# Two-layer hybrid forward pass: pooling-convolution mixer followed by sink attention

A Trainium2 kernel in Tile, and a series of changes to it. Each change is traced through the code, then its result is given.

Layer 0 walks six token chunks: `prep` loads, normalises and transposes rows into operands, `mixers` runs twelve `pair` calls per chunk, and `outproj` adds the residual and writes `x1d` and `x1s` in DRAM. Float32 operands are split into a high and a low F32R part, and TensorE sums three products per block in PSUM, which ScalarE and VectorE evacuate. During chunks 2 to 5, `conv_load`, `conv_split` and `conv_store` also pass 56 granules of layer-1 weights through `cv` tiles, which share the two "x" slots of `xp1` with the `xt` tiles of `prep`, into the DRAM tiles `wq`. Layer 1 reads `x1d` and, through `load_w`, `wq`, and computes the gated attention. The scheduler derives the waits from tile accesses and slots, while the Python lists `todo`, `loaded` and `parted` decide which granule each call handles.

## The inputs

The reference program's inputs, by name, type and shape:

~~~text
x_prompt: float32 [1, 4096, 1024]
x_sample: float32 [8, 1, 1024]
state_pool: float32 [1, 8, 15, 512]
state_conv: float32 [1, 8, 2, 512]
cache_k: float32 [1, 8, 128, 4, 64]
cache_v: float32 [1, 8, 128, 4, 64]
norm_g: float32 [2, 1024]
w_in_even: float32 [1, 1024, 3072]
pool_w: float32 [1, 4, 128, 128]
pool_scale: float32 [1, 512]
conv_w: float32 [1, 3, 512]
w_out_even: float32 [1, 1024, 1024]
w_in_odd: float32 [1, 1024, 2560]
q_norm_g: float32 [1, 64]
k_norm_g: float32 [1, 64]
attn_sinks: float32 [1, 16]
w_out_odd: float32 [1, 1024, 1024]
~~~

## The kernel

This version passes the check below. Parts that the changes do not touch are left out, as marked.

~~~python
from contextlib import ExitStack
import concourse.bass as bass
import concourse.tile as tile
from concourse import mybir
from concourse.masks import make_identity
from concourse._compat import with_exitstack
F32 = mybir.dt.float32
F32R = mybir.dt.float32r
U8 = mybir.dt.uint8
AF = mybir.ActivationFunctionType
ALU = mybir.AluOpType
AX = mybir.AxisListType
PSUM = bass.MemoryType.PSUM
DRAM = bass.MemoryType.DRAM
P = 128
D = 1024
KT = D // P
SEQ = 4096
NB = SEQ // P
NS = 8
EPS = 1e-6
NH = 16
NKV = 4
HD = 64
CB = 4
NCH = NB // CB
S_AT = NCH - 1
NEG = -1e30
L0_CHUNKS = [(0, 384)] + [(384 + 768 * i, 768) for i in range(4)] + [(3456, 640)]
X2 = 3
KC = 4
FZ = 2
AHEAD = 3
LEAD = 8
T_AT = (1, 3, 4, 5, 9, 11, 12, 14)
XL_LEAD, XN_LEAD, NORM_LAG = 18, 8, 4
Q0_AT, Q1_AT = (1, 4, 6, 11), (2, 4, 8, 14)
K_AT, KT_AT = (1, 5, 10, 11), (4, 9, 12, 14)
Y_STEP = 3
EARLY = 8
PACE = (0.75, 0.9, 0.8, 1.0, 1.05)
PACE0 = (1.05, 0.95, 0.95)
PACE7 = (1.0, 1.0, 1.1, 0.95)
PROBS, OUT = 2, 3
ORDER = "op-0-q1-"
SB = 3
@with_exitstack
def hybrid_kernel(
    ctx: ExitStack,
    tc: tile.TileContext,
    x_prompt, x_sample, state_pool, state_conv, cache_k, cache_v, norm_g, w_in_even, pool_w,
    pool_scale, conv_w, w_out_even, w_in_odd, q_norm_g, k_norm_g, attn_sinks, w_out_odd, rope_cs,
    y_prompt, y_sample, npool_p, npool_s, nconv_p, nconv_s, nk_p, nv_p, nk_s, nv_s,
):
    nc = tc.nc
    act, dve, pool, pe, sp = nc.scalar, nc.vector, nc.gpsimd, nc.tensor, nc.sync
    def f(ap):
        return ap.bitcast(F32)
    def acopy(out, in_):
        return act.activation(out, in_, AF.Copy)
    def sub(out, a, b):
        return dve.tensor_tensor(out=out, in0=a, in1=b, op=ALU.subtract)
    def add(out, a, b):
        return dve.tensor_tensor(out=out, in0=a, in1=b, op=ALU.add)
    def mul(out, a, b):
        return dve.tensor_tensor(out=out, in0=a, in1=b, op=ALU.mult)
    def split(hi, lo, src):
        acopy(hi, src)
        sub(lo, src, f(hi))
    xp_flat = x_prompt.rearrange("a t d -> (a t) d")
    yp_flat = y_prompt.rearrange("a t d -> (a t) d")
    xs_flat = x_sample.rearrange("b a d -> (b a) d")
    ys_flat = y_sample.rearrange("b a d -> (b a) d")
    cst = ctx.enter_context(tc.tile_pool(name="cst", bufs=1))
    dram = ctx.enter_context(tc.tile_pool(name="dram", bufs=1, space=DRAM))
    x1d = [dram.tile([P, D], F32, tag=f"x1_{i}", name=f"x1_{i}") for i in range(NB)]
    ident = cst.tile([P, P], F32, tag="ident", name="ident")
    make_identity(nc, ident)
    mh = cst.tile([P, 8], F32, tag="mh", name="mh")
    pool.memset(mh, -0.5)
    x1s = dram.tile([NS, D], F32, tag="x1s", name="x1s")
    gt = cst.tile([P, 2, KT], F32, tag="gt", name="gt")[:, 0]
    with nc.allow_non_contiguous_dma(reason="per-channel gains"):
        sp.dma_start(gt, norm_g[1].rearrange("(k p) -> p k", p=P))
    w_in1 = w_in_odd[0].rearrange("(k p) e -> p k e", p=P)
    w_out1 = w_out_odd[0].rearrange("(k p) e -> p k e", p=P)
    def cols(w, c0):
        return [(w, c0, k) for k in range(KT)]
    def z_cols(pairs):
        return [("z", zp, k2) for zp in pairs for k2 in range(4)]
    def granule(key):
        kind, c, k = key
        if kind == "z":
            e0 = 1536 + c * 256
            return w_in1[:, 2 * k:2 * k + 2, e0:e0 + 256], [2 * k, 2 * k + 1]
        if kind == "in":
            return w_in1[:, k, c:c + 512], [k]
        return w_out1[:, k, c:c + 512], []
    wq = {key: dram.tile([P, 2, 512], F32, tag=f"wq{i}", name=f"wq{i}") for i, key in enumerate(
        z_cols(range(4)) + cols("in", 0) + cols("in", 1024) + cols("in", 512) + cols("out", 0)
        + cols("out", 512))}
    NOSYNC = mybir.DependencyInfo(mybir.DependencyClass.NoSync, mybir.DependencyReason.DATA)
    order = []
    def rstd(ssq, n, w, scale, eps, sm, tag):
        t = sm.tile([P, w], F32, tag=f"{tag}t", name=f"{tag}t")
        r = sm.tile([P, w], F32, tag=f"{tag}r", name=f"{tag}r")
        i = pool.tensor_scalar(out=t[:n], in0=ssq, scalar1=scale, scalar2=eps, op0=ALU.mult,
                               op1=ALU.add)
        if 0 < len(order) < 6:
            tc.add_manual_dep(i.ins, order[-1].ins.name, NOSYNC, reason="one chain after another")
        order.append(pool.tensor_tensor(out=r[:n], in0=t[:n], in1=mh[:n, :w], op=ALU.pow))
        return r
    def bcast_rows(row, n):
        return row.partition_broadcast(n)
    def normed(xt, ht, n, gb, sm, junk=None):
        ss = sm.tile([P, 1], F32, tag="ss", name="ss")
        if junk is None:
            act.activation(ht[:n], xt[:n], AF.Square, accum_out=ss[:n])
        else:
            act.activation(junk, xt.rearrange("p (k c) -> p k c", c=P), AF.Square, accum_out=ss)
        r = rstd(ss[:n], n, 1, 1.0 / D, EPS, sm, "rn")
        dve.scalar_tensor_tensor(out=ht[:n], in0=xt[:n], scalar=r[:n, 0:1], in1=gb[:n],
                                 op0=ALU.mult, op1=ALU.mult)
    def to_channels(ht, tr_pool, hh, hl, c0):
        for half in range(2):
            tr = tr_pool.tile([P, 4, P], F32, tag="tr", name="tr")
            for k in range(4):
                kt = 4 * half + k
                pe.transpose(tr[:, k, :], ht[:, kt * P:(kt + 1) * P], ident)
            ks = slice(4 * half, 4 * half + 4)
            split(hh[:, ks, c0:c0 + P], hl[:, ks, c0:c0 + P], tr)
    def samples_to_channels(ht, tr_pool, tag="tr"):
        tr = tr_pool.tile([P, 4, P], F32, tag=tag, name="trs")
        v = tr.rearrange("p a b -> p (a b)")[:, :KT * NS].rearrange("p (k s) -> p k s", s=NS)
        for kt in range(KT):
            pe.transpose(v[:, kt, :], ht[:NS, kt * P:(kt + 1) * P], ident[:NS, :NS])
        return v
    with ExitStack() as l1:
        wp = l1.enter_context(tc.tile_pool(name="wp1", bufs=1))
        hp = l1.enter_context(tc.tile_pool(name="hp1", bufs=1))
        yp = l1.enter_context(tc.tile_pool(name="yp1", bufs=1))
        xp = l1.enter_context(tc.tile_pool(name="xp1", bufs=2))
        tp = l1.enter_context(tc.tile_pool(name="tp1", bufs=2))
        sm = l1.enter_context(tc.tile_pool(name="sm1", bufs=3))
        c1 = l1.enter_context(tc.tile_pool(name="c1", bufs=1))
        pb = l1.enter_context(tc.tile_pool(name="pb1", bufs=6, space=PSUM))
        pt = l1.enter_context(tc.tile_pool(name="pt1", bufs=2, space=PSUM))
        w_in = w_in_even[0].rearrange("(k p) e -> p k e", p=P)
        w_out = w_out_even[0].rearrange("(k p) e -> p k e", p=P)
        wsc = [dram.tile([P, 4, 4, P], F32, tag=f"wsc{i}", name=f"wsc{i}") for i in range(12)]
        AT = {"A11": (0, 0), "A12": (0, 1), "S2": (1, 0), "S1": (1, 1), "S3": (2, 0), "S4": (2, 1),
              "A22": (3, 0)}
        gb = c1.tile([P, D], F32, tag="gb", name="gb")
        pwl = c1.tile([P, 4, P], F32R, tag="pwl", name="pwl")
        pwh = c1.tile([P, 4, P], F32R, tag="pwh", name="pwh")
        psc = c1.tile([P, 4], F32, tag="psc", name="psc")
        cw = c1.tile([P, 3, 4], F32, tag="cw", name="cw")
        rc = c1.tile([P, 16], F32, tag="rc", name="rc")
        ucar = c1.tile([P, 4, 15], F32, tag="ucar", name="ucar")
        vcar = c1.tile([P, 4, 2], F32, tag="vcar", name="vcar")
        stp = c1.tile([P, 4, NS, 16], F32, tag="stp", name="stp")
        stc = c1.tile([P, 4, NS, 3], F32, tag="stc", name="stc")
        def parts(raw, eng=None):
            wh = wp.tile([P, 2, 4, P], F32R, tag="wh", name="wh", bufs=3)
            wl = wp.tile([P, 2, 4, P], F32R, tag="wl", name="wl", bufs=3)
            n = raw.shape[1]
            acopy(wh[:, :n], raw)
            (eng or dve).tensor_tensor(out=wl[:, :n], in0=raw, in1=f(wh[:, :n]), op=ALU.subtract)
            return wh, wl
        def raw_tile(name="wr"):
            return wp.tile([P, 2, 4, P], F32, tag="wr", name=name, bufs=3)
        def load_block(eb):
            raw = raw_tile()
            sp.dma_start(raw.rearrange("p a k e -> p (a k) e"), w_in[:, :, eb * P:(eb + 1) * P])
            return raw
        first_w = []
        def block_parts(eb, odd):
            return parts(first_w.pop(0) if first_w else load_block(eb), pool if odd else None)
        BLOCKS = [b for g in range(4) for b in ((g, 4 + g), (12 + g, 16 + g), (20 + g, 8 + g))]
        summed = []
        def make_sums(pair):
            ra, rb = (load_block(e) for e in BLOCKS[pair])
            s12, s34 = (xp.tile([P, 2, 4, P], F32, tag="x", name=n, bufs=2) for n in ("s12", "s34"))
            pool.tensor_tensor(out=s12[:, 1], in0=rb[:, 0], in1=rb[:, 1], op=ALU.add)
            pool.tensor_tensor(out=s12[:, 0], in0=s12[:, 1], in1=ra[:, 0], op=ALU.subtract)
            pool.tensor_tensor(out=s34[:, 0], in0=ra[:, 0], in1=rb[:, 0], op=ALU.subtract)
            pool.tensor_tensor(out=s34[:, 1], in0=ra[:, 1], in1=s12[:, 0], op=ALU.subtract)
            summed.append((ra, rb, s12, s34))
        def operands(ci, pair):
            if ci > 1:
                out = [parts(load_block(BLOCKS[pair][0]))]
                for i in range(2):
                    raw = raw_tile()
                    sp.dma_start(raw, wsc[pair][:, 2 * i:2 * i + 2])
                    out.append(parts(raw))
                raw = raw_tile()
                e0 = BLOCKS[pair][1] * P
                sp.dma_start(raw[:, 0], w_in[:, 4:8, e0:e0 + P])
                out.append(parts(raw[:, 0:1]))
                return out
            if not summed:
                make_sums(pair)
            ra, rb, s12, s34 = summed.pop()
            out = [parts(ra), parts(s12), parts(s34), parts(rb[:, 1:2])]
            sp.dma_start(wsc[pair][:, 0:2], s12)
            sp.dma_start(wsc[pair][:, 2:4], s34)
            if pair + 1 < len(BLOCKS):
                make_sums(pair + 1)
            return out
        todo = list(wq)
        loaded, parted = [], []
        def conv_load():
            if todo:
                key = todo.pop(0)
                t = xp.tile([P, 2, 512], F32R, tag="x", name="cv", bufs=2)
                raw = f(t[:, 1])
                src, gains = granule(key)
                act.dma_start(raw.rearrange("p (k e) -> p k e", k=2) if len(gains) > 1 else raw, src)
                loaded.append((key, t, gains))
        def conv_split():
            if loaded:
                key, t, gains = loaded.pop(0)
                raw = f(t[:, 1])
                if not gains:
                    split(t[:, 0], t[:, 1], raw)
                w = 512 // max(len(gains), 1)
                for i, kt in enumerate(gains):
                    c = slice(i * w, i * w + w)
                    act.activation(t[:, 0, c], raw[:, c], AF.Copy, scale=gt[:, kt:kt + 1])
                    dve.scalar_tensor_tensor(out=t[:, 1, c], in0=raw[:, c],
                                             scalar=gt[:, kt:kt + 1], in1=f(t[:, 0, c]),
                                             op0=ALU.mult, op1=ALU.subtract)
                parted.append((key, t))
        def conv_store():
            if parted:
                key, t = parted.pop(0)
                sp.dma_start(wq[key], f(t))
        def load_out(src):
            raw = wp.tile([P, 2, 512], F32, tag="wr", name="wro", bufs=3)
            sp.dma_start(raw, src)
            wh = wp.tile([P, 2, 512], F32R, tag="wh", name="who", bufs=3)
            wl = wp.tile([P, 2, 512], F32R, tag="wl", name="wlo", bufs=3)
            split(wh, wl, raw)
            return wh, wl
        def setup():
            pw = tp.tile([P, 4, P], F32, tag="b12", name="pw", bufs=1)
            sp.dma_start(pw, pool_w[0].rearrange("g c e -> c g e"))
            split(pwh, pwl, pw)
            with nc.allow_non_contiguous_dma(reason="small per-channel vectors"):
                sp.dma_start(psc, pool_scale[0].rearrange("(g p) -> p g", p=P))
                sp.dma_start(cw, conv_w[0].rearrange("k (g p) -> p k g", p=P))
# ... lines 252 to 255 left out
        def setup_sample():
            sp_raw = tp.tile([P, 512], F32, tag="b12", name="sp_raw", bufs=1)
            sp.dma_start(sp_raw[:120], state_pool[0].rearrange("b r c -> (b r) c"))
            trp = pt.tile([P, 4, P], F32, tag="tr", name="tr")
# ... lines 260 to 263 left out
            sc_raw = tp.tile([P, 512], F32, tag="b12", name="sc_raw", bufs=1)
            sp.dma_start(sc_raw[:16], state_conv[0].rearrange("b r c -> (b r) c"))
            trc = pt.tile([P, 4, P], F32, tag="tr", name="tr")
# ... lines 267 to 272 left out
        def x_norm0(xt, n, junk):
            ss = sm.tile([P, 1], F32, tag="ss", name="ss")
            act.activation(junk[:n], xt[:n].rearrange("p (k c) -> p k c", c=junk.shape[-1]),
                           AF.Square, accum_out=ss[:n])
            r = rstd(ss[:n], n, 1, 1.0 / D, EPS, sm, "rn")
            dve.scalar_tensor_tensor(out=xt[:n], in0=xt[:n], scalar=r[:n, 0:1], in1=gb[:n],
                                     op0=ALU.mult, op1=ALU.mult)
        def prep0():
            n = L0_CHUNKS[0][1]
            both = [yp.tile([P, KT, 2 * n], F32R, tag=t, name=f"{t}0") for t in ("yh", "yl")]
# ... lines 283 to 289 left out
        def prep(ci):
# ... lines 291 to 293 left out
            N = n // 2 + (NS // 2 if last else 0)
            bh = hp.tile([P, 3, 4, N], F32R, tag="bh", name="bh")
            bl = hp.tile([P, 3, 4, N], F32R, tag="bl", name="bl")
            th = hp.tile([P, 4, 4, N], F32R, tag="th", name="th")
            tl = hp.tile([P, 4, 4, N], F32R, tag="tl", name="tl")
            yield bh, bl, th, tl
            def operand_cols(c0, w, quad):
                cs = slice(c0, c0 + w)
                def temp(tag, bufs):
                    return tp.tile([P, 4, P], F32, tag=tag, name=tag, bufs=bufs)[:, :, :w]
                def part(i, t):
                    split(th[:, i, :, cs], tl[:, i, :, cs], t)
# ... lines 306 to 325 left out
            for i in range(np2):
                xs = []
                m = min(P, n // 2 - i * P)
                for j in (1, 0):
                    xt = xp.tile([P, D], F32, tag="x", name="xt", bufs=2)
# ... lines 331 to 336 left out
                def quad(k, j):
                    tr = pt.tile([P, 4, P], F32, tag="tr", name="tr")[:, :, :m]
                    for q in range(4):
                        kt = 4 * k + q
                        pe.transpose(tr[:, q, :], xs[j][:m, kt * P:(kt + 1) * P], ident[:m, :m])
                    return tr
# ... lines 343 to 345 left out
            if last:
                xs1 = xp.tile([P, D], F32, tag="x", name="xs1", bufs=2)
                sp.dma_start(xs1[:NS], xs_flat)
                sj = xp.tile([P, KT, P], F32, tag="x", name="sj", bufs=2)
# ... lines 350 to 354 left out
        def mixers(ci, X, yh, yl, side=iter(())):
            t0, n = L0_CHUNKS[ci]
            plain = ci == 0
            last = ci == len(L0_CHUNKS) - 1
            NP = 1 if plain else 2
            L = n // NP
            hs = NS // 2 if last else 0
            w = WX = L + hs
            if plain:
                hh, hl = X
            else:
                bh, bl, th, tl = X
                B = {"B11": (bh, bl, 0), "B21": (bh, bl, 1), "B22": (bh, bl, 2), "T1": (th, tl, 0),
                     "T2": (th, tl, 1), "T3": (th, tl, 2), "T4": (th, tl, 3)}
            def bank(name):
                return pb.tile([P, 512], F32, tag="b", name=name)[:, :w]
            def pair(i, blocks, out11, out12, out22, mid=None):
                if plain:
                    for e in range(2):
                        wh, wl = block_parts(blocks[e], e == 1)
                        ps = bank("ps")
                        for kt in range(KT):
                            for k, (u_, v_) in enumerate(((wh, hh), (wh, hl), (wl, hh))):
                                pe.matmul(ps, lhsT=u_[:, kt // 4, kt % 4, :], rhs=v_[:, kt, :],
                                          start=kt == 0 and k == 0, stop=kt == KT - 1 and k == 2)
                        if e == 0:
                            out11(ps, None)
                            if mid is not None:
                                mid()
                    return ps
                gr = operands(ci, i)
                if ci > 1:
                    conv_split()
                    conv_load()
                def mm(ps, a, b, start=False):
                    gi, at = AT[a]
                    wh, wl = gr[gi]
                    xh, xl, o = B[b]
                    for kt in range(4):
                        for i, (u_, v_) in enumerate(((wh, xh), (wh, xl), (wl, xh))):
                            pe.matmul(ps, lhsT=u_[:, at, kt, :], rhs=v_[:, o, kt, :],
                                      start=start and kt == 0 and i == 0, stop=kt == 3 and i == 2,
                                      skip_group_check=True)
                def kept(ps, name):
                    t = tp.tile([P, WX], F32, tag="cp", name=name, bufs=2)[:, :w]
                    acopy(t, ps)
                    return t
# ... lines 402 to 404 left out
                y = bank("py")
                mm(y, "A12", "B21", start=True)
                out11(y, p1)
                if mid is not None:
                    mid()
                if ci > 1 and i in (5, 11):
                    conv_store()
                    conv_split()
                    conv_load()
# ... lines 414 to 418 left out
                mm(x, "S3", "T3")
# ... lines 420 to 423 left out
                if ci > 1:
                    conv_store()
                return x
            def plus(out, a, b):
                if b is None:
                    acopy(out, a)
                else:
                    add(out, a, b)
            def put_y(kt, pi, fn):
                y = tp.tile([P, WX], F32, tag="dy", name="y")
                fn(y)
                put_split(kt, pi, y)
            def put_split(kt, pi, y):
                for o, i, m in ((pi * L, 0, L), (n + pi * hs, L, hs)):
                    if m:
                        split(yh[:, kt, o:o + m], yl[:, kt, o:o + m], y[:, i:i + m])
            for g in range(4):
                win = 2 << g
                us = [tp.tile([P, 15 + WX], F32, tag="uv", name="u") for _ in range(NP)]
                zs = [tp.tile([P, WX], F32, tag="z", name="za") for _ in range(NP)]
                def into_u(pi):
                    def fn(a, b):
                        plus(us[pi][:, 15:15 + L], a[:, :L], b if b is None else b[:, :L])
                        if hs:
                            add(stp[:, g, pi * hs:pi * hs + hs, 15], a[:, L:w], b[:, L:w])
                    return fn
                def pooled(pi):
# ... lines 451 to 454 left out
                    for s in range(g + 1):
                        st = 1 << s
                        nx = tp.tile([P, 15 + WX], F32, tag="sum", name="nx", bufs=2)
# ... lines 458 to 460 left out
                    d = tp.tile([P, WX], F32, tag="dy", name="d")
                    dve.scalar_tensor_tensor(out=d[:, :L], in0=cur[:, 15:15 + L], scalar=1.0 / win,
                                             in1=u[:, 15:15 + L], op0=ALU.mult, op1=ALU.subtract)
                    if ci == 0 and pi == 0:
                        k = win - 1
                        hd = sm.tile([P, 16], F32, tag="hd", name="hd")
                        mul(hd[:, :k], cur[:, 15:15 + k], rc[:, :k])
                        sub(d[:, :k], hd[:, :k], u[:, 15:15 + k])
                    if hs:
                        b0, b1 = pi * hs, pi * hs + hs
                        smp = sm.tile([P, NS], F32, tag="smp", name="smp")
# ... lines 472 to 476 left out
                    dh = tp.tile([P, WX], F32R, tag="dh", name="dh")
                    dl = tp.tile([P, WX], F32R, tag="dl", name="dl")
                    split(dh, dl, d)
                    return dh, dl
                def into(t):
                    return lambda a, b: plus(t, a, b)
                def silu_(t, src):
                    act.activation(t, src, AF.Silu)
                def out_z2(a, b):
                    add(zs[1], a, b)
                    silu_(zs[1], zs[1])
# ... lines 488 to 500 left out
                cs_ = [tp.tile([P, WX], F32, tag="c", name="c") for _ in range(NP)]
                vs = [tp.tile([P, 15 + WX], F32, tag="uv", name="vv") for _ in range(NP)]
                def out_v2(a, b):
                    add(vs[1][:, 2:2 + w], a, b)
                c21 = pair(3 * g + 1, (12 + g, 16 + g), into(cs_[0]), into(cs_[-1]), out_v2, linear)
                ts_ = []
                for pi in range(NP):
# ... lines 508 to 514 left out
                    t = tp.tile([P, WX], F32, tag="dl", name="t")
# ... lines 516 to 530 left out
                def gated(pi):
                    def fn(a, b):
                        z = tp.tile([P, WX], F32, tag="z", name="zb")
                        if b is None:
                            silu_(z, a)
                        else:
                            add(z, a, b)
                            silu_(z, z)
                        mul(ts_[pi], ts_[pi], z)
                    return fn
                ys = [None]
                def out_b2(a, b):
                    ys[0] = tp.tile([P, WX], F32, tag="dy", name="yb2")
                    add(ys[0], a, b)
# ... lines 545 to 551 left out
            def tails(src, n_rows, dst):
                tr = pt.tile([P, 4, P], F32, tag="tr", name="trt")
                for g in range(4):
                    pe.transpose(tr[:n_rows, g, :], src(g), ident)
                o = tp.tile([P, 512], F32, tag="b12", name="tail", bufs=1)
                acopy(o[:n_rows], tr[:n_rows].rearrange("p a b -> p (a b)"))
                sp.dma_start(dst, o[:n_rows])
# ... lines 559 to 563 left out
        def outproj(ci, yh, yl, ysk=None):
            t0, n = L0_CHUNKS[ci]
            if ysk is not None:
                pool.memset(f(ysk), 0.0)
                dve.tensor_copy(ysk[:, :, 0:NS], f(yh[:, :, n:n + NS]))
                dve.tensor_copy(ysk[:, :, 32:40], f(yl[:, :, n:n + NS]))
            nt = n // P
            def residual(i, cs_, xr=None):
                if xr is None:
                    xr = xp.tile([P, 512], F32, tag="xr", name="xr", bufs=2)
                sp.dma_start(xr, xp_flat[t0 + i * P:t0 + (i + 1) * P, cs_])
                return xr
            for half in range(2):
                cs_ = slice(half * 512, half * 512 + 512)
                acc = [pb.tile([P, 512], F32, tag="b", name="pso") for _ in range(nt)]
                res = None
                pss = pt.tile([P, 512], F32, tag="tr", name="pss") if ysk is not None else None
                for q in range(4):
                    wh, wl = load_out(w_out[:, 2 * q:2 * q + 2, cs_])
                    if q == 3 and ysk is not None:
                        xs = xp.tile([P, 512], F32, tag="xr", name="xs", bufs=2)
                        sp.dma_start(xs[:NS], xs_flat[:, cs_])
                        two = [xp.tile([P, 2, 512], F32, tag="x", name="xr4", bufs=2)
                               for _ in range(2)]
                        res = [residual(i, cs_, two[i // 2][:, i % 2] if i < 4 else None)
                               for i in range(nt)]
                    for i in range(nt):
                        ts_ = slice(i * P, (i + 1) * P)
                        for e in range(2):
                            kt = 2 * q + e
                            pe.matmul(acc[i], lhsT=yh[:, kt, ts_], rhs=wh[:, e, :],
                                      start=kt == 0, stop=False)
                            pe.matmul(acc[i], lhsT=yl[:, kt, ts_], rhs=wh[:, e, :],
                                      start=False, stop=False)
                            pe.matmul(acc[i], lhsT=yh[:, kt, ts_], rhs=wl[:, e, :],
                                      start=False, stop=kt == KT - 1)
                    if ysk is not None:
                        for e in range(2):
                            kt = 2 * q + e
                            pe.matmul(pss[:40], lhsT=ysk[:, kt, :], rhs=wh[:, e, :],
                                      start=kt == 0, stop=False)
                            pe.matmul(pss[:40], lhsT=ysk[:, kt, :], rhs=wl[:, e, :],
                                      start=False, stop=kt == KT - 1)
                if ysk is not None:
                    lo8 = tp.tile([P, 512], F32, tag="b12", name="lo8", bufs=1)
                    acopy(lo8[:NS], pss[32:40])
                    add(lo8[:NS], pss[0:NS], lo8[:NS])
                    add(xs[:NS], xs[:NS], lo8[:NS])
                    sp.dma_start(x1s[:, cs_], xs[:NS])
                for i in range(nt):
                    xr = res[i] if res else residual(i, cs_)
                    add(xr, acc[i], xr)
                    sp.dma_start(x1d[t0 // P + i][:, cs_], xr)
        early = []
        for i in range(3):
            if i < 2:
                xt = xp.tile([P, D], F32, tag="x", name="xe", bufs=2)
            else:
                xt = wp.tile([P, D], F32, tag="wr", name="xw", bufs=3)
            sp.dma_start(xt, xp_flat[i * P:(i + 1) * P, :])
            early.append(xt)
            if i == 0:
                sp.dma_start(gb, norm_g[0].partition_broadcast(P))
                first_w.append(load_block(0))
        first_w.append(load_block(4))
        hh, hl, yh0, yl0 = prep0()
        setup()
# ... lines 631 to 635 left out
        for ci in range(1, len(L0_CHUNKS)):
            n = L0_CHUNKS[ci][1]
            last = ci + 1 == len(L0_CHUNKS)
            yh, yl = (yp.tile([P, KT, n + (NS + 40 if last else 0)], F32R, tag=t, name=t)
                      for t in ("yh", "yl"))
            mixers(ci, nxt, yh, yl)
            if not last:
                side = prep(ci + 1)
                nxt = next(side)
                for _ in side:
                    pass
            if last:
                conv_split()
                conv_store()
            outproj(ci, yh, yl, yh[:, :, n + NS:] if last else None)
    DEBUG = globals().get("DEBUG_L1")
    if DEBUG:
        for i in range(NB):
            sp.dma_start(yp_flat[i * P:(i + 1) * P, :], x1d[i])
        sp.dma_start(ys_flat, x1s)
        return
    wp = ctx.enter_context(tc.tile_pool(name="wp2", bufs=1))
    kp = ctx.enter_context(tc.tile_pool(name="kp2", bufs=1))
    kh = kp.tile([P, NKV, CB + 1, P], F32R, tag="kh", name="kh")
    kl = kp.tile([P, NKV, CB + 1, P], F32R, tag="kl", name="kl")
    xp = ctx.enter_context(tc.tile_pool(name="xp2", bufs=1))
    hp = ctx.enter_context(tc.tile_pool(name="hp2", bufs=1))
    rp = ctx.enter_context(tc.tile_pool(name="rp2", bufs=2))
    tp = ctx.enter_context(tc.tile_pool(name="tp2", bufs=1))
    sm = ctx.enter_context(tc.tile_pool(name="sm2", bufs=3))
    c2 = ctx.enter_context(tc.tile_pool(name="c2", bufs=1))
    pb = ctx.enter_context(tc.tile_pool(name="pb2", bufs=4, space=PSUM))
    pso = ctx.enter_context(tc.tile_pool(name="pso", bufs=2, space=PSUM))
    pt = ctx.enter_context(tc.tile_pool(name="pt2", bufs=2, space=PSUM))
    X = {}
    def x_load(c, i):
        xt = xp.tile([P, D], F32, tag="x", name="xt2", bufs=X2)
        sp.dma_start(xt, x1d[c * CB + i])
        X[c, i] = xt
    for i in range(X2):
        x_load(0, i)
    gq = c2.tile([P, 4, HD], F32, tag="gq", name="gq")
    for i, src in enumerate((q_norm_g[0], k_norm_g[0])):
        sp.dma_start(gq[:, 2 * i, :], src.partition_broadcast(P))
        sp.dma_start(gq[:, 2 * i + 1, 0:32], src[32:64].partition_broadcast(P))
        sp.dma_start(gq[:, 2 * i + 1, 32:64], src[0:32].partition_broadcast(P))
    sink = c2.tile([P, NH + 8], F32, tag="sink", name="sink")[:, :NH]
    sp.dma_start(sink, attn_sinks[0].partition_broadcast(P))
    nsink = c2.tile([P, NH], F32, tag="nsink", name="nsink")
    dve.tensor_scalar(out=nsink, in0=sink, scalar1=-1.0, scalar2=None, op0=ALU.mult)
    pmask = c2.tile([P, P], U8, tag="pmask", name="pmask")
    ones = tp.tile([P, P], F32, tag="s", name="ones", bufs=SB)
# ... lines 688 to 691 left out
    neg = hp.tile([P, 1], F32, tag="neg", name="neg", bufs=1)
    pool.memset(neg, NEG)
    vt = c2.tile([P, CB + 1, NKV, P], F32R, tag="vt", name="vt")
# ... lines 695 to 697 left out
    def load_w(key):
        t = wp.tile([P, 2, 512], F32R, tag="w", name="w2", bufs=6)
        C["load"] = sp.dma_start(f(t), wq[key])
        if key[0] == "z":
            return tuple(t[:, i].rearrange("p (k e) -> p k e", k=2) for i in range(2))
        return t[:, 0], t[:, 1]
    def not_ahead(i):
        tc.add_manual_dep(i.ins, C["load"].ins.name, NOSYNC, reason="not ahead of the weights")
    plan, ready = [], []
    def plan_cols(w, c0):
        plan.extend(cols(w, c0))
    def plan_z(pairs):
        plan.extend(z_cols(pairs))
    def next_w(n):
        while plan and len(ready) < n + AHEAD:
            ready.append(load_w(plan.pop(0)))
        return [ready.pop(0) for _ in range(n)]
    S = {}
    def stream_cols(stats, stk=None):
        acc = [pb.tile([P, 512], F32, tag="b", name="pst") for _ in stats]
        accs = pt.tile([P, 512], F32, tag="tr", name="pssm") if stk is not None else None
# ... lines 719 to 731 left out
        yield acc, accs
    def mm_samples(ps, stk, wh, wl, kt, n):
        pe.matmul(ps[:40, :n], lhsT=stk[:, kt, :], rhs=wh, start=kt == 0, stop=False)
        pe.matmul(ps[:40, :n], lhsT=stk[:, kt, :], rhs=wl, start=False, stop=kt == KT - 1)
    def get_samples(ps, n, dst, plus=None):
        acopy(dst, ps[32:40, :n])
        add(dst, ps[0:NS, :n], dst)
        if plus is not None:
            add(dst, dst, plus)
    def tok(c, name_h, name_l, b):
        ts_ = slice(b * P, (b + 1) * P)
        cc = C[c]
        return (lambda kt: cc[name_h][:, kt, ts_]), (lambda kt: cc[name_l][:, kt, ts_])
    C = {}
    def start_T(c):
        hh = hp.tile([P, KT, 512], F32R, tag="h", name="hh2", bufs=4)
        hl = hp.tile([P, KT, 512], F32R, tag="h", name="hl2", bufs=4)
        C[c] = dict(hh=hh, hl=hl, z=[], q={}, yh=None, yl=None, y=[], k2={})
    def norm_rows(xt, ht, n):
        ss = xp.tile([P, 2], F32, tag="ss", name="ss2", bufs=3)
        for i in range(2):
            jk = xp.tile([P, 512], F32, tag="jk", name="jk", bufs=1)
            act.activation(jk[:n], xt[:, i * 512:i * 512 + 512], AF.Square,
                           accum_out=ss[:n, i:i + 1])
        dve.tensor_tensor(out=ss[:n, 0:1], in0=ss[:n, 0:1], in1=ss[:n, 1:2], op=ALU.add)
        r = rstd(ss[:n, 0:1], n, 1, 1.0 / D, EPS, xp, "rn")
        dve.tensor_scalar(out=ht, in0=xt, scalar1=r[:n, 0:1], scalar2=None, op0=ALU.mult)
    def x_norm(c, i):
        norm_rows(X[c, i], X[c, i], P)
    def x_turn(c, i, half):
# ... lines 762 to 765 left out
        tr = pt.tile([P, 4, P], F32, tag="tr", name="trx")
# ... lines 767 to 771 left out
    def sample_T(c):
        if c == S_AT:
            samp = xp.tile([P, D], F32, tag="x", name="samp", bufs=X2)
# ... lines 775 to 778 left out
            stk = xp.tile([P, 2, KT, 40], F32R, tag="x", name="stk", bufs=X2)
# ... lines 780 to 788 left out
    def gen_Z(c, pairs=range(4)):
        cc = C[c]
        for zp in pairs:
            z = tp.tile([P, 2, 512], F32, tag="z", name="z", bufs=6)
            acc = [pb.tile([P, 512], F32, tag="b", name="psz") for _ in range(2)]
            accs = pt.tile([P, 512], F32, tag="tr", name="pssz") if c == S_AT else None
# ... lines 795 to 814 left out
    def silu(c, lo, hi, sample=False):
        C[c]["gated"] = min(hi, len(C[c]["z"]))
        for z in C[c]["z"][lo:hi]:
            i = act.activation(z, z, AF.Silu)
            if C.get("exp") is not None:
                tc.add_manual_dep(i.ins, C["exp"].ins.name, NOSYNC, reason="activation tables")
        if sample:
            act.activation(S["z"], S["z"], AF.Silu)
    def rope_tables(rows, n):
        raw = tp.tile([P, 2, HD], F32, tag="raw", name="raw", bufs=1)
        sp.dma_start(raw[:n], rows)
        tb = tp.tile([P, 4, HD], F32, tag="tab", name="tab", bufs=4)
        for i in range(4):
            pool.tensor_tensor(out=tb[:n, i, :], in0=raw[:n, i % 2, :], in1=gq[:n, i, :],
                               op=ALU.mult)
        return tb
    def rope(src, n, h, tb, qk, a, b):
        sv = src.rearrange("p (h t d) -> p h t d", h=h, t=2)
        av = a.rearrange("p (h t d) -> p h t d", h=h, t=2)
        bv = b.rearrange("p (h t d) -> p h t d", h=h, t=2)
        Ct = tb[:n, 2 * qk, :].unsqueeze(1).to_broadcast([n, h, HD])
        for t in range(2):
            mul(bv[:, :, t, :], sv[:, :, 1 - t, :],
                tb[:n, 2 * qk + 1, 32 * t:32 * t + 32].unsqueeze(1).to_broadcast([n, h, 32]))
        mul(a.rearrange("p (h d) -> p h d", h=h), src.rearrange("p (h d) -> p h d", h=h), Ct)
    def gen_Q(c, half):
# ... lines 841 to 848 left out
        for b in range(CB):
            q = tp.tile([P, 512], F32, tag="q", name="q", bufs=4)
# ... lines 851 to 857 left out
    def q_chain(c, half, b, q):
        tb = C[c]["tab"][b]
        t2 = tp.tile([P, 512], F32, tag="t2", name="t2", bufs=2)
        act.activation(t2, q, AF.Square)
        ss = sm.tile([P, 8], F32, tag="qss", name="qss", bufs=2)
        dve.tensor_reduce(ss, t2.rearrange("p (h d) -> p h d", d=HD), axis=AX.X, op=ALU.add)
        rq = tp.tile([P, 8], F32, tag="rq", name="rq", bufs=9)
# ... lines 865 to 870 left out
    def gen_KV(c):
# ... lines 872 to 880 left out
        for b in range(CB):
            ps = acc[0][b]
            kd = tp.tile([P, 256], F32, tag="kd", name="kd", bufs=4)
# ... lines 884 to 886 left out
            if c * CB + b == NB - 1:
                vo = tp.tile([P, 512], F32, tag="t2", name="vo", bufs=2)[:, 0:256]
# ... lines 889 to 895 left out
    def k_chain(c, b, kd):
        tb = C[c]["tab"][b]
        t2 = tp.tile([P, 512], F32, tag="t2", name="t2k", bufs=2)[:, 0:256]
        act.activation(t2, kd, AF.Square)
        ss = sm.tile([P, 4], F32, tag="kss", name="kss", bufs=2)
# ... lines 901 to 905 left out
        k2 = tp.tile([P, NKV, P], F32, tag="s", name="k2", bufs=SB)
        def twice(t):
            return t.rearrange("p (h d) -> p h d", d=HD).unsqueeze(2).to_broadcast([P, NKV, 2, HD])
# ... lines 909 to 912 left out
    def k_transpose(c, b):
        k2 = C[c]["k2"][b]
        tr = pt.tile([P, 4, P], F32, tag="tr", name="trk")
        for h in range(NKV):
            pe.transpose(tr[:, h, :], k2[:, h], ident)
        split(kh[:, :, b + 1, :], kl[:, :, b + 1, :], tr)
        C[c]["keys"] = b + 1
    def att_q(c, b, half):
        q, rq = C[c]["q"][(b, half)]
        tr = pt.tile([P, 4, P], F32, tag="tr", name="trq")
        for j in range(4):
            pe.transpose(tr[:, j, :], q[:, j * P:(j + 1) * P], ident)
        qt = tp.tile([P, 2, 4, P], F32R, tag="qt", name="qt", bufs=1)
# ... lines 926 to 930 left out
    G = {}
    def att_scores(c, g, j):
# ... lines 933 to 936 left out
        if j == 0:
            st["s"] = tp.tile([P, 4, P], F32, tag="s", name="s", bufs=SB)
        s = st["s"]
        mk = pmask.unsqueeze(1).to_broadcast([P, 2, P])
        sc = pso.tile([P, 2, 256], F32, tag="o", name="sc")
# ... lines 942 to 953 left out
    def att_softmax(c, g):
# ... lines 955 to 959 left out
        st = sm.tile([P, 6, 4], F32, tag="st", name="st", bufs=3)
# ... lines 961 to 972 left out
    def att_probs(c, g):
# ... lines 974 to 976 left out
        tr = pt.tile([P, 4, P], F32, tag="tr", name="trp")
        for h in range(4):
            pe.transpose(tr[:, h, :], s[:, h, :], ident)
        ph = tp.tile([P, 4, P], F32R, tag="ph", name="ph", bufs=1)
        pl = tp.tile([P, 4, P], F32R, tag="pl", name="pl", bufs=1)
        split(ph, pl, tr)
        parts = []
        for x, t in ((ph, "qh"), (pl, "ql")):
            if not first:
                y = tp.tile([P, 4, P], F32R, tag=t, name=t, bufs=1)
# ... lines 987 to 993 left out
    def att_out(c, g):
# ... lines 995 to 997 left out
        o = pso.tile([P, 4, P], F32, tag="o", name="o")
# ... lines 999 to 1002 left out
        t = tp.tile([P, 2, P], F32, tag="ot", name="ot", bufs=2)
# ... lines 1004 to 1014 left out
    def start_y(c):
        C[c]["yh"] = hp.tile([P, KT, 512], F32R, tag="h", name="yh2", bufs=4)
        C[c]["yl"] = hp.tile([P, KT, 512], F32R, tag="h", name="yl2", bufs=4)
        for i in range(14):
            later(1 + Y_STEP * i, put_y, c, 1)
    def put_y(c, n):
        cc = C[c]
        for ks, ts_, zz in cc["y"][:n]:
            split(cc["yh"][:, ks, ts_], cc["yl"][:, ks, ts_], zz)
        cc["y"] = cc["y"][n:]
# ... lines 1025 to 1027 left out
        def s0(k):
            qt = att_q(c, (k // 2) % CB, k // 8)
            G[c, k]["qt"] = G[c, k + 1]["qt"] = qt
# ... lines 1031 to 1053 left out
    def gen_O(c, half):
# ... lines 1055 to 1060 left out
        for b in range(CB):
            if c == NCH - 1:
                xr = tp.tile([P, D], F32, tag="z", name="xr3", bufs=6)[:, 0:512]
            else:
                xr = rp.tile([P, 512], F32, tag="xr", name="xr2")
# ... lines 1066 to 1068 left out
        if c == S_AT:
            o8 = rp.tile([P, 512], F32, tag="xr", name="o8")
# ... lines 1071 to 1073 left out
    def pause(n):
        for _ in range(n):
            yield
    def gen_S():
# ... lines 1078 to 1080 left out
        st = rp.tile([P, 8], F32, tag="sst", name="sst", bufs=1)
# ... lines 1082 to 1085 left out
        sw = tp.tile([P, D], F32, tag="z", name="s_sw", bufs=6)
        sq, w1 = sw[0:32], sw[32:64]
        misc = tp.tile([P, D], F32, tag="z", name="s_misc", bufs=6)
        act.activation(sq[:NS], q, AF.Square)
        ss = sm.tile([P, 16], F32, tag="sqs", name="sqs", bufs=1)
        dve.tensor_reduce(ss[:NS], sq[:NS].rearrange("p (h d) -> p h d", d=HD), axis=AX.X,
                          op=ALU.add)
        mh16 = sm.tile([P, 16], F32, tag="mh16", name="mh16", bufs=1)
        pool.memset(mh16[:NS], -0.5)
        yield from pause(2)
        r = sm.tile([P, 16], F32, tag="sqr", name="sqr", bufs=1)
# ... lines 1097 to 1119 left out
        def rows(cache, b, c0):
            t = tp.tile([P, 256], F32, tag="kc", name="kc", bufs=KC)
            not_ahead(sp.dma_start(t[1:P], cache[0, b, 1:P].rearrange("t h d -> t (h d)")))
            sp.dma_start(t[0:1], kv[b:b + 1, c0:c0 + 256])
            return t
        kb = [rows(cache_k, b, 0) for b in range(KC)]
        yield from pause(6)
        trq = pt.tile([P, 4, P], F32, tag="tr", name="trsq")
# ... lines 1128 to 1139 left out
        for b in range(NS):
            tr = pt.tile([P, 4, P], F32, tag="tr", name="trsk")
            for pr in range(2):
                pe.transpose(tr[:, pr, :], kb[b][:, pr * P:(pr + 1) * P], ident)
            kt_ = tp.tile([P, 2, P], F32, tag="ot", name="ktb", bufs=2)
# ... lines 1145 to 1154 left out
        tr = pt.tile([P, 4, P], F32, tag="tr", name="trs2")
# ... lines 1156 to 1166 left out
        tr = pt.tile([P, 4, P], F32, tag="tr", name="trsz")
# ... lines 1168 to 1173 left out
        tr = pt.tile([P, 4, P], F32, tag="tr", name="trs3")
# ... lines 1175 to 1177 left out
        po = pt.tile([P, 4, P], F32, tag="tr", name="s_o")
# ... lines 1179 to 1202 left out
    def later(n, fn, *a):
        due.append((clock[0] + n, fn, a))
        due.sort(key=lambda t: t[0])
    def tick():
        clock[0] += 1
        while due and due[0][0] <= clock[0]:
            _, fn, a = due.pop(0)
            fn(*a)
    def run(g, side=None, pace=()):
        owed = 0.0
        for n, _ in enumerate(g):
            tick()
            if side is not None:
                owed += pace[min(n, len(pace) - 1)]
                while owed >= 1.0:
                    owed -= 1.0
                    next(side, None)
    def paced(total, *parts):
        w = [x for k, x in parts for _ in range(k)]
        return [total * x / (sum(w) - w[-1]) for x in w]
    def chain(*gs):
        for g in gs:
            yield from g
    def both(a, b):
        for _ in a:
            if "go" in S:
                next(b, None)
            yield
        yield from b
    def early(c, g):
        while "done" not in S:
            yield
        put_y(c, len(C[c]["y"]))
        for _ in range(EARLY):
            next(g)
            yield
    def call(fn, *a):
        fn(*a)
        return
        yield
# ... lines 1243 to 1254 left out
    ATT = 1 + ORDER.count("-") * (16 + OUT - 1)
# ... lines 1256 to 1321 left out
_INS = ["x_prompt", "x_sample", "state_pool", "state_conv", "cache_k", "cache_v", "norm_g", "w_in_even",
        "pool_w", "pool_scale", "conv_w", "w_out_even", "w_in_odd", "q_norm_g", "k_norm_g", "attn_sinks",
        "w_out_odd"]
_OUTS = [(1, SEQ, D), (NS, 1, D), (1, 1, 15, 512), (1, NS, 15, 512), (1, 1, 2, 512), (1, NS, 2, 512),
         (1, 1, P, NKV, HD), (1, 1, P, NKV, HD), (1, NS, P, NKV, HD), (1, NS, P, NKV, HD)]
def _rope_table():
    import numpy as np
    inv = (10000.0 ** (-np.arange(32) / 32)).astype(np.float32)
    pos = np.concatenate([np.arange(SEQ), [8192]]).astype(np.float32)
    ang = (pos[:, None] * inv[None, :]).astype(np.float64)
    c, s = np.cos(ang).astype(np.float32), np.sin(ang).astype(np.float32)
    return np.stack([np.concatenate([c, c], 1), np.concatenate([-s, s], 1)], 1)
def kernel(**inputs):
# ... lines 1335 to 1340 left out
    for name, a in data:
        arrays[f"in_{name}_dram"] = a
        args.append(nc.dram_tensor(f"in_{name}_dram", a.shape, mybir.dt.from_np(a.dtype),
                                   kind="ExternalInput").ap())
    for i, shape in enumerate(_OUTS):
        args.append(nc.dram_tensor(f"out_{i}_dram", shape, F32, kind="ExternalOutput").ap())
# ... lines 1347 to 1351 left out
~~~

## The check

Each version is built for the chip and then run in the instruction-level simulator with its race detector on. The run must end, and the outputs must be finite and agree with the reference within bounds. A version can fail by a data race (a PSUM bank conflict among them), a semaphore race, a deadlock, NaN or inf, wrong values, a read of memory that it has not written, or a refusal by the build. The simulator fills memory that was never written with NaN and refuses most reads of bytes that still belong to an earlier tile. Tile gives a tile its slot at its first write; tiles of one tag take their slots in the order in which the code first writes them, while other ready work may be reordered; a deadlock over slots is found when the kernel is built.

## Change 1, to the kernel above

~~~diff
--- before.py
+++ after.py
@@ -82,6 +82,11 @@
     gt = cst.tile([P, 2, KT], F32, tag="gt", name="gt")[:, 0]
     with nc.allow_non_contiguous_dma(reason="per-channel gains"):
         sp.dma_start(gt, norm_g[1].rearrange("(k p) -> p k", p=P))
+    gqk = cst.tile([P, 2, HD], F32, tag="gqk", name="gqk")
+    for i, src in enumerate((q_norm_g[0], k_norm_g[0])):
+        sp.dma_start(gqk[:, i, :], src.partition_broadcast(P))
+    sink = cst.tile([P, NH], F32, tag="sink", name="sink")
+    sp.dma_start(sink, attn_sinks[0].partition_broadcast(P))
     w_in1 = w_in_odd[0].rearrange("(k p) e -> p k e", p=P)
     w_out1 = w_out_odd[0].rearrange("(k p) e -> p k e", p=P)
     def cols(w, c0):
@@ -217,16 +222,20 @@
                 src, gains = granule(key)
                 act.dma_start(raw.rearrange("p (k e) -> p k e", k=2) if len(gains) > 1 else raw, src)
                 loaded.append((key, t, gains))
-        def conv_split():
+        def conv_split(behind=None):
+            def order(i):
+                if behind is not None:
+                    tc.add_manual_dep(i.ins, behind.ins.name, NOSYNC, reason="not in front of it")
             if loaded:
                 key, t, gains = loaded.pop(0)
                 raw = f(t[:, 1])
                 if not gains:
-                    split(t[:, 0], t[:, 1], raw)
+                    order(acopy(t[:, 0], raw))
+                    sub(t[:, 1], raw, f(t[:, 0]))
                 w = 512 // max(len(gains), 1)
                 for i, kt in enumerate(gains):
                     c = slice(i * w, i * w + w)
-                    act.activation(t[:, 0, c], raw[:, c], AF.Copy, scale=gt[:, kt:kt + 1])
+                    order(act.activation(t[:, 0, c], raw[:, c], AF.Copy, scale=gt[:, kt:kt + 1]))
                     dve.scalar_tensor_tensor(out=t[:, 1, c], in0=raw[:, c],
                                              scalar=gt[:, kt:kt + 1], in1=f(t[:, 0, c]),
                                              op0=ALU.mult, op1=ALU.subtract)
@@ -383,9 +392,7 @@
                                 mid()
                     return ps
                 gr = operands(ci, i)
-                if ci > 1:
-                    conv_split()
-                    conv_load()
+                copies = []
                 def mm(ps, a, b, start=False):
                     gi, at = AT[a]
                     wh, wl = gr[gi]
@@ -397,31 +404,34 @@
                                       skip_group_check=True)
                 def kept(ps, name):
                     t = tp.tile([P, WX], F32, tag="cp", name=name, bufs=2)[:, :w]
-                    acopy(t, ps)
+                    copies.append(acopy(t, ps))
                     return t
                 x = bank("px")
                 mm(x, "A11", "B11", start=True)
                 p1 = kept(x, "p1")
+                if ci > 1:
+                    conv_split(copies[-1])
+                    conv_load()
                 y = bank("py")
                 mm(y, "A12", "B21", start=True)
                 out11(y, p1)
                 if mid is not None:
                     mid()
-                if ci > 1 and i in (5, 11):
-                    conv_store()
-                    conv_split()
-                    conv_load()
                 mm(x, "S2", "T2")
                 u2 = kept(x, "u2")
                 z = bank("pz")
                 mm(z, "S1", "T1", start=True)
                 p5 = kept(z, "p5")
+                if ci > 1:
+                    conv_store()
                 mm(x, "S3", "T3")
                 out22(x, p5)
                 mm(z, "S4", "B22")
                 out12(z, u2)
                 mm(x, "A22", "T4")
-                if ci > 1:
+                if ci > 1 and i in (4, 10):
+                    conv_split(copies[-1])
+                    conv_load()
                     conv_store()
                 return x
             def plus(out, a, b):
@@ -675,13 +685,11 @@
     for i in range(X2):
         x_load(0, i)
     gq = c2.tile([P, 4, HD], F32, tag="gq", name="gq")
-    for i, src in enumerate((q_norm_g[0], k_norm_g[0])):
-        sp.dma_start(gq[:, 2 * i, :], src.partition_broadcast(P))
-        sp.dma_start(gq[:, 2 * i + 1, 0:32], src[32:64].partition_broadcast(P))
-        sp.dma_start(gq[:, 2 * i + 1, 32:64], src[0:32].partition_broadcast(P))
-    sink = c2.tile([P, NH + 8], F32, tag="sink", name="sink")[:, :NH]
-    sp.dma_start(sink, attn_sinks[0].partition_broadcast(P))
-    nsink = c2.tile([P, NH], F32, tag="nsink", name="nsink")
+    for i in range(2):
+        pool.tensor_copy(gq[:, 2 * i, :], gqk[:, i, :])
+        pool.tensor_copy(gq[:, 2 * i + 1, 0:32], gqk[:, i, 32:64])
+        pool.tensor_copy(gq[:, 2 * i + 1, 32:64], gqk[:, i, 0:32])
+    nsink = c2.tile([P, NH + 8], F32, tag="nsink", name="nsink")[:, :NH]
     dve.tensor_scalar(out=nsink, in0=sink, scalar1=-1.0, scalar2=None, op0=ALU.mult)
     pmask = c2.tile([P, P], U8, tag="pmask", name="pmask")
     ones = tp.tile([P, P], F32, tag="s", name="ones", bufs=SB)
~~~

The change moves the conversion of the layer-1 weights to other points of `pair`, orders the copies in `conv_split` behind a `kept` copy, and loads `gqk` and `sink` early into `cst`. Two things are to be checked: whether `gq` and `nsink` get the same values from `gqk` and `sink`, and whether every `cv` tile can release its "x" slot without waiting on work that needs that slot.

`gqk[:, i, :]` holds a whole gain vector on every partition. The three `pool.tensor_copy` calls place it in `gq[:, 2 * i, :]` and its swapped halves in `gq[:, 2 * i + 1, :]`, as the old loads did. `sink` keeps its 16 columns, and `nsink` is a slice of the same width, so both values stand.

For `ci > 1` every pair runs `conv_split(copies[-1])` and then `conv_load()`. Pair 11 of chunk 2 thus ends with one `cv` tile in `loaded`. Its split is written in pair 0 of chunk 3, where `order` puts the ACT copy behind that pair's `p1` copy.

Tag "x" of `xp1` has two slots, and the unsplit `cv` tile holds one. `prep(3)` gathers two `xt` tiles in `xs` for `quad`: the first takes the other slot, the second waits. The `cv` slot needs the split and its store, the split needs `p1`, `p1` needs `mm(x, "A11", "B11", start=True)`, that needs `bh` from `prep(3)`, and `bh` needs the waiting `xt`. The circle is closed.

Verdict: it deadlocks.

Result: the version deadlocked.

~~~text
DeadlockException: Deadlock detected!
Tile xt_5931 (needed by I-5932, InstDMACopy from kernel.py::341) is waiting for a slot of tag 'x' of pool 'xp1' (bufs=2); all of that tag's slots are held by cv_5820, xt_5922.
Tile wh_6530 (needed by I-6532, InstActivation from kernel.py::60) is waiting for a slot of tag 'wh' (without tag= or offset=, a tile's tag is its name) of pool 'wp1' (bufs=3); all of that tag's slots are held by wh_6512, wh_6518, wh_6524.
Tile wr_6675 (needed by I-6676, InstDMACopy from kernel.py::199) is waiting for a slot of tag 'wr' (without tag= or offset=, a tile's tag is its name) of pool 'wp1' (bufs=3); all of that tag's slots are held by wr_6528, wr_6663, wr_6669.
[cut]
~~~

## Change 2, to the kernel above

~~~diff
--- before.py
+++ after.py
@@ -82,6 +82,11 @@
     gt = cst.tile([P, 2, KT], F32, tag="gt", name="gt")[:, 0]
     with nc.allow_non_contiguous_dma(reason="per-channel gains"):
         sp.dma_start(gt, norm_g[1].rearrange("(k p) -> p k", p=P))
+    gqk = cst.tile([P, 2, HD], F32, tag="gqk", name="gqk")
+    for i, src in enumerate((q_norm_g[0], k_norm_g[0])):
+        sp.dma_start(gqk[:, i, :], src.partition_broadcast(P))
+    sink = cst.tile([P, NH], F32, tag="sink", name="sink")
+    sp.dma_start(sink, attn_sinks[0].partition_broadcast(P))
     w_in1 = w_in_odd[0].rearrange("(k p) e -> p k e", p=P)
     w_out1 = w_out_odd[0].rearrange("(k p) e -> p k e", p=P)
     def cols(w, c0):
@@ -217,16 +222,20 @@
                 src, gains = granule(key)
                 act.dma_start(raw.rearrange("p (k e) -> p k e", k=2) if len(gains) > 1 else raw, src)
                 loaded.append((key, t, gains))
-        def conv_split():
+        def conv_split(behind=None):
+            def order(i):
+                if behind is not None:
+                    tc.add_manual_dep(i.ins, behind.ins.name, NOSYNC, reason="not in front of it")
             if loaded:
                 key, t, gains = loaded.pop(0)
                 raw = f(t[:, 1])
                 if not gains:
-                    split(t[:, 0], t[:, 1], raw)
+                    order(acopy(t[:, 0], raw))
+                    sub(t[:, 1], raw, f(t[:, 0]))
                 w = 512 // max(len(gains), 1)
                 for i, kt in enumerate(gains):
                     c = slice(i * w, i * w + w)
-                    act.activation(t[:, 0, c], raw[:, c], AF.Copy, scale=gt[:, kt:kt + 1])
+                    order(act.activation(t[:, 0, c], raw[:, c], AF.Copy, scale=gt[:, kt:kt + 1]))
                     dve.scalar_tensor_tensor(out=t[:, 1, c], in0=raw[:, c],
                                              scalar=gt[:, kt:kt + 1], in1=f(t[:, 0, c]),
                                              op0=ALU.mult, op1=ALU.subtract)
@@ -383,9 +392,7 @@
                                 mid()
                     return ps
                 gr = operands(ci, i)
-                if ci > 1:
-                    conv_split()
-                    conv_load()
+                copies = []
                 def mm(ps, a, b, start=False):
                     gi, at = AT[a]
                     wh, wl = gr[gi]
@@ -397,31 +404,35 @@
                                       skip_group_check=True)
                 def kept(ps, name):
                     t = tp.tile([P, WX], F32, tag="cp", name=name, bufs=2)[:, :w]
-                    acopy(t, ps)
+                    copies.append(acopy(t, ps))
                     return t
                 x = bank("px")
                 mm(x, "A11", "B11", start=True)
                 p1 = kept(x, "p1")
+                if ci > 1:
+                    conv_split(copies[-1])
+                    if i < 11:
+                        conv_load()
                 y = bank("py")
                 mm(y, "A12", "B21", start=True)
                 out11(y, p1)
                 if mid is not None:
                     mid()
-                if ci > 1 and i in (5, 11):
-                    conv_store()
-                    conv_split()
-                    conv_load()
                 mm(x, "S2", "T2")
                 u2 = kept(x, "u2")
                 z = bank("pz")
                 mm(z, "S1", "T1", start=True)
                 p5 = kept(z, "p5")
+                if ci > 1:
+                    conv_store()
                 mm(x, "S3", "T3")
                 out22(x, p5)
                 mm(z, "S4", "B22")
                 out12(z, u2)
                 mm(x, "A22", "T4")
-                if ci > 1:
+                if ci > 1 and i in (2, 5, 8):
+                    conv_split(copies[-1])
+                    conv_load()
                     conv_store()
                 return x
             def plus(out, a, b):
@@ -675,13 +686,11 @@
     for i in range(X2):
         x_load(0, i)
     gq = c2.tile([P, 4, HD], F32, tag="gq", name="gq")
-    for i, src in enumerate((q_norm_g[0], k_norm_g[0])):
-        sp.dma_start(gq[:, 2 * i, :], src.partition_broadcast(P))
-        sp.dma_start(gq[:, 2 * i + 1, 0:32], src[32:64].partition_broadcast(P))
-        sp.dma_start(gq[:, 2 * i + 1, 32:64], src[0:32].partition_broadcast(P))
-    sink = c2.tile([P, NH + 8], F32, tag="sink", name="sink")[:, :NH]
-    sp.dma_start(sink, attn_sinks[0].partition_broadcast(P))
-    nsink = c2.tile([P, NH], F32, tag="nsink", name="nsink")
+    for i in range(2):
+        pool.tensor_copy(gq[:, 2 * i, :], gqk[:, i, :])
+        pool.tensor_copy(gq[:, 2 * i + 1, 0:32], gqk[:, i, 32:64])
+        pool.tensor_copy(gq[:, 2 * i + 1, 32:64], gqk[:, i, 0:32])
+    nsink = c2.tile([P, NH + 8], F32, tag="nsink", name="nsink")[:, :NH]
     dve.tensor_scalar(out=nsink, in0=sink, scalar1=-1.0, scalar2=None, op0=ALU.mult)
     pmask = c2.tile([P, P], U8, tag="pmask", name="pmask")
     ones = tp.tile([P, P], F32, tag="s", name="ones", bufs=SB)
~~~

The change reschedules `conv_load`, `conv_split` and `conv_store` within `pair`, skips one load in the last pair, orders the split copies behind a `kept` copy, and preloads `gqk` and `sink`. Two things are to be checked: whether no `cv` tile holds an "x" slot that `prep` needs before the ordering copy can run, and whether the loads over all chunks cover every key of `wq`.

In a pair of chunks 2 to 5, `conv_split` takes the granule loaded last (none in pair 0), `conv_load` follows if `i < 11`, and `conv_store` comes after `p5`. Pairs 2, 5 and 8 repeat split, load and store at their end, where the load takes the slot freed by the store after `p5`. Pair 10 leaves one granule; pair 11 splits and stores it and loads none. `loaded` and `parted` are empty when `prep(ci + 1)` writes its first `xt`.

Each split waits on a `kept` copy of its own pair, which needs operands of the current chunk and slots that earlier work frees. The `xt` tiles behind the operands were written before the chunk's first `cv`. No ordering edge leads to a later "x" tile.

A chunk makes 11 + 3 = 14 loads, and four chunks make 56. `wq` has 16 "z" keys and five groups of 8, also 56, so `todo` ends empty and each tile is stored. The calls under `if last:` find empty lists. `gq` gets the same vectors and swapped halves from `gqk`, and `nsink` the same 16 columns.

Verdict: it passes the check.

Result: the version passed the check.

## Change 3, on top of change 2

~~~diff
--- before.py
+++ after.py
@@ -615,16 +615,19 @@
                                       start=kt == 0, stop=False)
                             pe.matmul(pss[:40], lhsT=ysk[:, kt, :], rhs=wl[:, e, :],
                                       start=False, stop=kt == KT - 1)
-                if ysk is not None:
-                    lo8 = tp.tile([P, 512], F32, tag="b12", name="lo8", bufs=1)
-                    acopy(lo8[:NS], pss[32:40])
-                    add(lo8[:NS], pss[0:NS], lo8[:NS])
-                    add(xs[:NS], xs[:NS], lo8[:NS])
-                    sp.dma_start(x1s[:, cs_], xs[:NS])
                 for i in range(nt):
-                    xr = res[i] if res else residual(i, cs_)
+                    xr = xp.tile([P, 512], F32, tag="xr", name="xr", bufs=2)
+                    sp.dma_start(xr, xp_flat[t0 + i * P:t0 + (i + 1) * P, cs_])
                     add(xr, acc[i], xr)
                     sp.dma_start(x1d[t0 // P + i][:, cs_], xr)
+                if ysk is not None:
+                    xr = xp.tile([P, 512], F32, tag="xr", name="xr", bufs=2)
+                    sp.dma_start(xr[:NS], xs_flat[:, cs_])
+                    add(xr[:NS], pss[0:NS], xr[:NS])
+                    lo8 = xp.tile([P, 512], F32, tag="xr", name="lo8", bufs=2)
+                    acopy(lo8[:NS], pss[32:40])
+                    add(xr[:NS], xr[:NS], lo8[:NS])
+                    sp.dma_start(x1s[:, cs_], xr[:NS])
         early = []
         for i in range(3):
             if i < 2:
@@ -655,9 +658,6 @@
                 nxt = next(side)
                 for _ in side:
                     pass
-            if last:
-                conv_split()
-                conv_store()
             outproj(ci, yh, yl, yh[:, :, n + NS:] if last else None)
     DEBUG = globals().get("DEBUG_L1")
     if DEBUG:
@@ -685,12 +685,17 @@
         X[c, i] = xt
     for i in range(X2):
         x_load(0, i)
+    gt = c2.tile([P, KT], F32, tag="gt", name="gt")
+    with nc.allow_non_contiguous_dma(reason="per-channel gains"):
+        sp.dma_start(gt, norm_g[1].rearrange("(k p) -> p k", p=P))
     gq = c2.tile([P, 4, HD], F32, tag="gq", name="gq")
-    for i in range(2):
-        pool.tensor_copy(gq[:, 2 * i, :], gqk[:, i, :])
-        pool.tensor_copy(gq[:, 2 * i + 1, 0:32], gqk[:, i, 32:64])
-        pool.tensor_copy(gq[:, 2 * i + 1, 32:64], gqk[:, i, 0:32])
-    nsink = c2.tile([P, NH + 8], F32, tag="nsink", name="nsink")[:, :NH]
+    for i, src in enumerate((q_norm_g[0], k_norm_g[0])):
+        sp.dma_start(gq[:, 2 * i, :], src.partition_broadcast(P))
+        sp.dma_start(gq[:, 2 * i + 1, 0:32], src[32:64].partition_broadcast(P))
+        sp.dma_start(gq[:, 2 * i + 1, 32:64], src[0:32].partition_broadcast(P))
+    sink = c2.tile([P, NH], F32, tag="sink", name="sink")
+    sp.dma_start(sink, attn_sinks[0].partition_broadcast(P))
+    nsink = c2.tile([P, NH], F32, tag="nsink", name="nsink")
     dve.tensor_scalar(out=nsink, in0=sink, scalar1=-1.0, scalar2=None, op0=ALU.mult)
     pmask = c2.tile([P, P], U8, tag="pmask", name="pmask")
     ones = tp.tile([P, P], F32, tag="s", name="ones", bufs=SB)
~~~

The change loads residual and sample rows of `outproj` through "xr" tiles at the end of each half, drops the last `conv_split` and `conv_store`, and loads `gt`, `gq` and `sink` in layer 1. Two things are to be checked: whether the two "xr" slots serve `xs`, `res`, `xr` and `lo8` in write order, and whether `pair` alone splits and stores every granule of `wq`.

In the last chunk `nt` is 5. At `q == 3`, `xs` and the fifth residual take the two "xr" slots, and the other four go into `two`. The new code reads none of these, so their slots come free when the loads end. Each `xr` of the loop is loaded, added to `acc[i]` and stored, which frees its slot for a later one.

The sample `xr` and `lo8` then occupy both slots. `lo8` is copied from `pss[32:40]`, the last `add` reads both and frees `lo8`, and the store to `x1s` frees the sample `xr`, so half 1 can write `xs`. Two slots suffice, since neither tile waits for a third one. Each `add` has at most one PSUM input.

In the version it starts from, a chunk loads 11 + 3 = 14 granules, and pair 11 splits and stores the last without loading, so four chunks finish 56, the size of `wq`. The dropped calls met empty lists. `conv_split` runs before `gt` is bound to the `c2` tile, so it reads the loaded `cst` tile; `gq` and `sink` receive the same inputs.

Verdict: it passes the check.

Result: the version passed the check.

## Change 4, on top of change 2

~~~diff
--- before.py
+++ after.py
@@ -430,7 +430,7 @@
                 mm(z, "S4", "B22")
                 out12(z, u2)
                 mm(x, "A22", "T4")
-                if ci > 1 and i in (2, 5, 8):
+                if ci > 1 and i in (4, 10):
                     conv_split(copies[-1])
                     conv_load()
                     conv_store()
~~~

The change moves the extra `conv_split`, `conv_load` and `conv_store` at the end of `pair` from three pairs of a chunk to two others. Two things are to be checked: whether the calls of `conv_load` over all chunks empty `todo`, so that every `wq` tile is written before `load_w` reads it, and whether no `cv` tile is still waiting for its split when `prep` takes the "x" slots.

`todo = list(wq)` starts with 16 "z" keys and five groups of 8, which is 56. Each `conv_load` pops one. In a chunk with `ci > 1`, the call after `p1` runs in the 11 pairs with `i < 11`, and the call at the end of `pair` runs for `i in (4, 10)`. That is 13 loads a chunk and 4 × 13 = 52 over chunks 2 to 5, so four keys stay in `todo`.

As to the slots, pair 10 splits and stores twice and leaves one loaded granule. Pair 11 splits it behind its own `p1`, stores it and loads nothing. Both lists are empty when `prep` asks for "x" slots, so no `cv` tile stands in its way.

The keys popped have indices 0 to 51. Group `cols("out", 512)` occupies 48 to 55, so the granules k = 4 to 7 of it are never copied, beginning with `wq52`. `load_w` reads that tile whole with `sp.dma_start(f(t), wq[key])`; its 128 × 2 × 512 elements were never written, and the simulator presents them as NaN.

Verdict: it produces NaN or inf.

Result: the version produced NaN or inf.

~~~text
NonfiniteError: wq52_159 has 131072 nan elements, 100%
~~~

## Change 5, on top of change 2

~~~diff
--- before.py
+++ after.py
@@ -411,8 +411,7 @@
                 p1 = kept(x, "p1")
                 if ci > 1:
                     conv_split(copies[-1])
-                    if i < 11:
-                        conv_load()
+                    conv_load()
                 y = bank("py")
                 mm(y, "A12", "B21", start=True)
                 out11(y, p1)
~~~

The change makes the `conv_load` after the `p1` copy unconditional, so that the last pair of each chunk also loads a granule. Two things are to be checked: whether every granule of `wq` is still loaded, split and stored once, and whether a `cv` tile loaded in the last pair can give up its "x" slot without waiting on a copy that depends on the `xt` tiles of `prep`.

With the guard gone, a chunk makes 12 loads after `p1` and 3 at the end of pairs 2, 5 and 8, which is 15. Chunks 2 to 4 would take 45 keys, and `if todo:` lets chunk 5 take the remaining 11, the last in pair 8, whose end splits and stores it. `loaded` and `parted` are first in, first out, so on paper each of the 56 granules is handled once.

Pair 11 of chunk 2 now loads a `cv` tile after its own split has been written. The next `conv_split(copies[-1])` stands in pair 0 of chunk 3, behind that pair's `p1` copy. Between them the code runs `prep(3)`.

Of the two "x" slots of `xp1`, the `cv` tile keeps one until it is split and stored. `prep(3)` fills `xs` with two `xt` tiles that `quad` transposes: one gets the free slot, its partner waits. The partner waits for the split, the split for `p1`, `p1` for the A11 × B11 matmuls, and these for `bh`, which `prep(3)` forms from both `xt` tiles. Nothing in this ring can start.

Verdict: it deadlocks.

Result: the version deadlocked.

~~~text
DeadlockException: Deadlock detected!
Tile xt_5938 (needed by I-5939, InstDMACopy from kernel.py::341) is waiting for a slot of tag 'x' of pool 'xp1' (bufs=2); all of that tag's slots are held by cv_5827, xt_5929.
Tile wh_6537 (needed by I-6539, InstActivation from kernel.py::60) is waiting for a slot of tag 'wh' (without tag= or offset=, a tile's tag is its name) of pool 'wp1' (bufs=3); all of that tag's slots are held by wh_6519, wh_6525, wh_6531.
Tile wr_6682 (needed by I-6683, InstDMACopy from kernel.py::199) is waiting for a slot of tag 'wr' (without tag= or offset=, a tile's tag is its name) of pool 'wp1' (bufs=3); all of that tag's slots are held by wr_6535, wr_6670, wr_6676.
[cut]
~~~

## Change 6, to the kernel above

~~~diff
--- before.py
+++ after.py
@@ -604,16 +604,19 @@
                                       start=kt == 0, stop=False)
                             pe.matmul(pss[:40], lhsT=ysk[:, kt, :], rhs=wl[:, e, :],
                                       start=False, stop=kt == KT - 1)
-                if ysk is not None:
-                    lo8 = tp.tile([P, 512], F32, tag="b12", name="lo8", bufs=1)
-                    acopy(lo8[:NS], pss[32:40])
-                    add(lo8[:NS], pss[0:NS], lo8[:NS])
-                    add(xs[:NS], xs[:NS], lo8[:NS])
-                    sp.dma_start(x1s[:, cs_], xs[:NS])
                 for i in range(nt):
-                    xr = res[i] if res else residual(i, cs_)
+                    xr = xp.tile([P, 512], F32, tag="xr", name="xr", bufs=2)
+                    sp.dma_start(xr, xp_flat[t0 + i * P:t0 + (i + 1) * P, cs_])
                     add(xr, acc[i], xr)
                     sp.dma_start(x1d[t0 // P + i][:, cs_], xr)
+                if ysk is not None:
+                    xr = xp.tile([P, 512], F32, tag="xr", name="xr", bufs=2)
+                    sp.dma_start(xr[:NS], xs_flat[:, cs_])
+                    add(xr[:NS], pss[0:NS], xr[:NS])
+                    lo8 = xp.tile([P, 512], F32, tag="xr", name="lo8", bufs=2)
+                    acopy(lo8[:NS], pss[32:40])
+                    add(xr[:NS], xr[:NS], lo8[:NS])
+                    sp.dma_start(x1s[:, cs_], xr[:NS])
         early = []
         for i in range(3):
             if i < 2:
@@ -644,9 +647,6 @@
                 nxt = next(side)
                 for _ in side:
                     pass
-            if last:
-                conv_split()
-                conv_store()
             outproj(ci, yh, yl, yh[:, :, n + NS:] if last else None)
     DEBUG = globals().get("DEBUG_L1")
     if DEBUG:
~~~

The change makes `outproj` load residual and sample rows into "xr" tiles after the matmuls, with the sample sum last, and removes the `conv_split` and `conv_store` before the last `outproj`. Two things are to be checked: whether every granule taken by `conv_load` is split and stored to `wq` within `pair`, and whether two "xr" slots suffice for `xs`, `res`, `xr` and `lo8` in write order.

Each pair of chunks 2 to 5 calls `conv_split`, then `conv_load`, and closes with `conv_store`. Pairs 5 and 11 add a store, a split and a load in the middle. That gives 48 + 8 = 56 loads, the size of `wq`, and 56 split calls, but the first split finds `loaded` empty, so `pair` performs only 55.

In pair 11 of chunk 5, the start splits granule 53 and loads 54. The middle stores 53, splits 54 and loads 55. The closing `conv_store` writes 54. Granule 55 stays in `loaded`, and the two calls that took it from there stood under the removed `if last:`.

The "xr" slots hold. `xs` and the fifth residual are only loaded and free their slots; each loop `xr` is released by its store; the sample `xr` and `lo8` use exactly two.

So `wq55`, key ("out", 512, 7), receives no store. `load_w` copies the whole tile into a "w" tile, and its 128 × 2 × 512 elements are the simulator's NaN fill.

Verdict: it produces NaN or inf.

Result: the version produced NaN or inf.

~~~text
NonfiniteError: wq55_157 has 131072 nan elements, 100%
~~~
